# A change to a kernel

A Trainium2 kernel in raw Bass. Each change is traced through the code before it is run; then its result is given, and at the end why.

## The inputs

From the reference program:

~~~python
D_MODEL = 1024
BATCH = 1
SEQ = 256
DEPTH = 2
HEAD_DIM = 64
A_HEADS = 8
B_HEADS = 4
C_HEADS = 4
A_WIDTH = A_HEADS * HEAD_DIM
B_WIDTH = B_HEADS * HEAD_DIM
C_WIDTH = C_HEADS * HEAD_DIM
MIX_WIDTH = A_WIDTH + B_WIDTH + C_WIDTH
MOBA_BLOCK = 256
MOBA_TOPK = 3
MOBA_QCHUNK = 128
RET_CHUNK = 256
MLSTM_CHUNK = 128
PAD_MULT = 256
CONV_K = 4
RMS_EPS = 1e-6
HEAD_NORM_EPS = 1e-5
ROPE_BASE = 10000.0
SPLIT_SIZES = [A_WIDTH] * 4 + [B_WIDTH] * 4 + [C_WIDTH] * 5 + [C_HEADS, C_HEADS]
N_IN = sum(SPLIT_SIZES)
DEPTH_2 = 1
GRID_W = 64
D_MIX = D_MODEL
N_Q_HEADS = 8
N_KV_HEADS = 2
GQA_GROUP = N_Q_HEADS // N_KV_HEADS
ATTN_W = N_Q_HEADS * HEAD_DIM
KV_W = N_KV_HEADS * HEAD_DIM
LRU_W = D_MIX - ATTN_W
LRU_BLOCKS = 8
LRU_BW = LRU_W // LRU_BLOCKS
LRU_C = 8.0
CONV_W = 4
CONV_PAD_L = 2
ROPE_THETA = 10000.0
ROPE_HALF = HEAD_DIM // 2
Q_BLOCK = 128
N_EXPERTS = 32
TOP_K = 4
D_FF = D_MODEL
SWIGLU_ALPHA = 1.702
SWIGLU_LIMIT = 7.0
MOE_BLOCK = 256
NORM_EPS = 1e-5
def setup_inputs(seed=0):
    out = dict(first_inputs(seed))
    for name, value in second_inputs(seed + 1).items():
        if name != "x":
            out[name + "_2"] = value
    return out
def setup_inputs(seed=0):
    import zlib
    import numpy as np
    out = dict(_drawn_inputs(seed))
    spreads = {}
    factors = {'b_gate_2': 8.0, 'b_up_2': 24.172, 'b_down_2': 8.0}
    for name, (base, spread) in spreads.items():
        noise = np.random.default_rng([zlib.crc32(name.encode()), seed]).standard_normal(out[name].shape)
        drawn = base * np.exp(spread * noise) if base else spread * noise
        out[name] = __import__('jax').numpy.asarray(drawn.astype(out[name].dtype))
    for name, factor in factors.items():
        out[name] = (out[name] * factor).astype(out[name].dtype)
    return out
~~~

## The kernel

This version passes the check below. Parts that the changes do not touch are left out, as marked.

~~~python
from contextlib import ExitStack
import numpy as np
import concourse.bass as bass
from concourse import mybir
F32 = mybir.dt.float32
I32 = mybir.dt.int32
U32 = mybir.dt.uint32
ALU = mybir.AluOpType
ACT = mybir.ActivationFunctionType
AX = mybir.AxisListType.X
P = 128
D = 1024
S = 256
TC = S // P
KC = D // P
HD = 64
# ... lines 17 to 21 left out
E = 32
TOPK = 4
T = 32
# ... lines 25 to 39 left out
EXPERT_TURNS = len(GATE_UP_LOADS) + len(DOWN_LOADS)
# ... lines 41 to 48 left out
RING = 9
RING_EXPERTS = 3
BIAS_ROUND = 4
MAX_BLOCKS = 64
PACK_DOWNS, PACK_COUNT = 64, 512
TABLE = MAX_BLOCKS + S // T
FIRST_EXPERTS = 2
# ... lines 56 to 62 left out
def spots_of_ranks():
    n = E - FIRST_EXPERTS
    pairs = n // 2
    spots = np.zeros(E, np.float32)
    spots[0:FIRST_EXPERTS] = np.arange(FIRST_EXPERTS)
    for light in range(pairs):
        inward = pairs - 1 - light
        at = inward // 2 if inward % 2 == 0 else pairs - 1 - inward // 2
        spots[FIRST_EXPERTS + light] = FIRST_EXPERTS + 2 * at
        spots[E - 1 - light] = FIRST_EXPERTS + 2 * at + 1
    return spots
def shape_constants():
# ... lines 75 to 89 left out
    for h in range(B_HEADS):
        for m0, n0, n1 in ((0, 0, 256), (128, 128, 256)):
            diff = (np.arange(n0, n1)[None, :] - (m0 + p)[:, None]).astype(f)
            dec.append(np.where(diff >= 0, np.exp(lg[h] * np.maximum(diff, 0)), 0.0) * SCALE)
# ... lines 94 to 108 left out
    t["hid_at"] = np.tile(((np.arange(MAX_BLOCKS) + HIDDEN - 1) % HIDDEN * QD).astype(f), (P, 1))
# ... lines 110 to 114 left out
    offset = np.where(e < FIRST_EXPERTS, 1000.0 * (e - FIRST_EXPERTS), e / 64.0)
# ... lines 116 to 119 left out
    at, pos = {}, 0
    for k, v in t.items():
        at[k] = (pos, v.shape[1])
        pos += v.shape[1]
    return np.concatenate([v.astype(f) for v in t.values()], 1), at
def build(nc, ins, out):
    consts_at = ins["consts_at"]
    ctx = ExitStack()
    with ctx:
# ... lines 129 to 212 left out
        n_through, packed = sb("n_through", [P, E], I32), sb("packed", [P, E], I32)
        expert_at = sb("expert_at", [P, E], I32)
        hid_at = sb("hid_at", [P, MAX_BLOCKS], I32)
        at = [0]
# ... lines 217 to 232 left out
        quarter = [slice(T * q, T * (q + 1)) for q in range(Q)]
# ... lines 234 to 254 left out
        assert len(weight_slot) == RING
# ... lines 256 to 285 left out
        dve_step = sem("dve_step")
# ... lines 287 to 289 left out
        mask_ready, gates_ready, count_ready = sem("mask_ready"), sem("gates_ready"), sem("count_ready")
# ... lines 291 to 314 left out
        def param(dst, src):
            param_loads.append((dst, src))
        row_loads = []
        for (key, n), name, pat in zip(ROWS1, ("norm_w", "conv_w", "conv_b"),
                                       ("l (c p) -> (l c) p", "l t (c p) -> (l t c) p", "l (c p) -> (l c) p")):
            r = DEPTH * COL1[key]
            row_loads.append((rows[r:r + DEPTH * n, :], ins[name].rearrange(pat, p=P)))
# ... lines 322 to 337 left out
        def _(sp):
# ... lines 339 to 345 left out
            def slot_free(turn, l):
                if turn >= SLOTS:
                    sp.wait_ge(pj_ready, l * PJ_L + (PJ_0 + 2 * (turn - SLOTS + 1)))
                elif turn in (3, 4):
                    sp.wait_ge(out_ready, l * OUT_L + (OUT_0 - 4 + turn))
                else:
                    sp.wait_ge(pj_ready, l * PJ_L + [1, 3, 5, 0, 0, 1][turn])
                sp.sem_inc(load_begun, 1)
            for l in range(DEPTH):
                w_in, w_out = ins["w_in"][l], ins["w_out"][l]
                for turn in range(LAYER_TURNS - 1):
                    slot_free(turn, l)
                    if turn < len(IN_GROUPS):
                        load_cols(turn % SLOTS, w_in, *IN_GROUPS[turn])
                    else:
                        load_cols(turn % SLOTS, w_out, 512 * (turn - len(IN_GROUPS)), 512)
                    if l == 0 and turn == 2:
                        sp.dma_start(const[:, 2 * P:], ins["consts"][:, 2 * P:]).then_inc(consts_in, 16)
                    if l == 0 and turn == 3:
# ... lines 365 to 368 left out
            for turn in range(BLOCK2_TURNS):
                slot_free(turn, DEPTH)
                if turn < len(IN2_GROUPS):
                    load_cols(turn, ins["w_in_2"][0], *IN2_GROUPS[turn])
                else:
                    load_cols(turn, ins["w_out_2"][0], 512 * (turn - len(IN2_GROUPS)), 512)
# ... lines 375 to 383 left out
            def load_of(n):
# ... lines 385 to 388 left out
                e, at = divmod(n - 4, EXPERT_TURNS)
# ... lines 390 to 402 left out
            for n in range(RING):
# ... lines 404 to 406 left out
                load_turn(slice(e, e + 1), at, n)
            def reload(one, first_n, turns):
                through, expert = {}, {}
                for n in range(first_n, first_n + turns):
                    e, at = load_of(n)
                    if e not in through:
                        through[e] = sp.value_load(n_through[0:1, one(e)], min_val=1, max_val=MAX_BLOCKS - 1)
# ... lines 414 to 423 left out
                    if n + RING < 4 + EXPERT_TURNS * (FIRST_EXPERTS - 1):
                        load_turn(slice(spot, spot + 1), at, n + RING)
                        continue
                    if spot not in expert:
                        expert[spot] = sp.value_load(expert_at[0:1, one(spot)], min_val=0, max_val=E - 1)
                    load_turn(bass.ds(expert[spot], 1), at, n + RING)
            static = lambda e: slice(e, e + 1)
            round_turns = RING_EXPERTS * EXPERT_TURNS
            rounds, rest = divmod(E * EXPERT_TURNS - RING - 4, round_turns)
            sp.wait_ge(count_ready, 5)
            reload(static, 0, 4)
            with sp.Fori(0, rounds) as turn:
                reload(lambda e: bass.ds(turn * RING_EXPERTS + e, 1), 4, round_turns)
            reload(static, 4 + rounds * round_turns, rest)
            for n, (c, h) in enumerate(((1, 0), (1, 1), (0, 1))):
                part = slice(512 * h, 512 * (h + 1))
# ... lines 440 to 443 left out
        def _(pool):
# ... lines 445 to 489 left out
            def next_hidden(j):
                at = pool.value_load(hid_at[0:1, bass.ds(j + 1, 1)], min_val=0, max_val=(HIDDEN - 1) * QD)
                pool.wait_ge(ex["ht_out"], j + 3)
                pool.wait_ge(ex["y"], j + 1)
                pool.tensor_copy(hT_sb, hT_all[:, bass.ds(at, QD)]).then_inc(ex["hs"], 1)
            pool.wait_ge(count_ready, 5)
            blocks = pool.value_load(n_total[0:1, 0:1], min_val=E, max_val=MAX_BLOCKS - 1)
# ... lines 497 to 501 left out
        def _(act):
# ... lines 503 to 509 left out
            def half_square(src, c, h, unread, at):
                part = slice(512 * h, 512 * (h + 1))
# ... lines 512 to 702 left out
            act.wait_ge(count_ready, 5)
            def turned_hidden(j, src=HTB):
                at = act.value_load(hid_at[0:1, bass.ds(j, 1)], min_val=0, max_val=(HIDDEN - 1) * QD)
                act.wait_ge(ex["ht"], j + 1)
                A(hT_all[:, bass.ds(at, QD)], src, ACT.Copy).then_inc(ex["ht_out"], 1)
            def gate_up(j):
                act.wait_ge(ex["g"], j + 1)
                act.wait_ge(ex["h"], j + 1)
                A(u_sb, UB[2 * T:4 * T, :], ACT.Copy).then_inc(ex["uc"], 1)
                act.wait_ge(ex["ht"], j + 1)
                A(xT, XTB, ACT.Copy).then_inc(ex["xt_out"], 1)
                turned_hidden(j)
                act.wait_ge(ex["gc"], j + 1)
                A(tanh_g, g_sb, ACT.Tanh, scale=SWIGLU_ALPHA / 2).then_inc(ex["eg"], 1)
            blocks = act.value_load(n_total[0:1, 0:1], min_val=E, max_val=MAX_BLOCKS - 1)
            with act.Fori(0, blocks) as j:
                gate_up(j)
# ... lines 720 to 732 left out
        def _(pe):
# ... lines 734 to 765 left out
            for l in range(DEPTH):
# ... lines 767 to 904 left out
                def out_rows(k, lhs, first=False, chunks=range(TC)):
                    for c in chunks:
                        for h in range(2):
                            mm(PJ[2 * c + h][:, :], lhs[:, P * c:P * (c + 1)], w_out[h][:, k, :], start=first, stop=False)
                pe.wait_ge(pj_used, l * PJ_L + 18)
                pe.wait_ge(sc_used, l * SC_L + 18)
                out_rows(0, agT[:, 0, :], first=True)
# ... lines 912 to 1085 left out
            assert sums is LB[3]
# ... lines 1087 to 1099 left out
            cols_of = [slice(QD * q, QD * (q + 1)) for q in range(Q)]
# ... lines 1101 to 1124 left out
            def down_product(slot, h, pieces=None):
                w = slot.rearrange("p (c n) -> p c n", c=4)
                for c in range(4):
                    if pieces:
                        pieces(c)
# ... lines 1130 to 1134 left out
            def biases():
                for q in range(Q):
                    of = slice(E * (q // 2), E * (q // 2 + 1))
                    i = mm(gate_up_bank(q), bsel[of, :], bias[of, 512 * (q % 2):512 * (q % 2 + 1)], start=True, stop=False,
                           skip_group_check=True)
                i.then_inc(ex["bias"], 1)
            def add_up(turn):
                for q in range(Q):
                    c = (q + turn) % 2
                    half = slice(QD * (q % 2), QD * (q % 2 + 1))
# ... lines 1145 to 1164 left out
                at = 2 * P + E * c
                mm(PJ[0][:, at:at + E], logitsT[:, P * c:P * (c + 1)], stacked, start=True, stop=True,
                   skip_group_check=True).then_inc(out_ready, 1)
            def begin_sums(n):
                c, h = n // 2, n % 2
                return mm(OUT[n][:, :], ident, x[:, c, 512 * h:512 * (h + 1)], start=True, stop=False, skip_group_check=True)
            turn_rows(0)
            first_turned = tr_n[0]
            begin_sums(0)
            turn_rows(1)
            pe.wait_ge(wr_in, 16)
            pe.wait_ge(hT0_ready, 1)
            pe.wait_ge(tr_used, first_turned)
            route(0)
            pe.wait_ge(tr_used, tr_n[0])
            route(1)
            pe.wait_ge(stacked_ready, 1)
            for c in range(TC):
                pe.wait_ge(logitsT_out, c + 1)
                turn_logits(c)
            for n in range(1, 3):
                begin_sums(n)
            pe.wait_ge(mask_ready, 1)
            before = K("tri")
            counts, totals = PJ[0], PJ[1]
            mm(counts[:, 0:E], before, mask[:, 0, :], start=True, stop=True)
            mm(counts[:, E:2 * E], ones, mask[:, 0, :], start=True, stop=False, skip_group_check=True)
            mm(counts[:, E:2 * E], before, mask[:, 1, :], start=False, stop=True, skip_group_check=True).then_inc(out_ready, 1)
            mm(totals[:, 0:E], ones, mask[:, 0, :], start=True, stop=False, skip_group_check=True)
            mm(totals[:, 0:E], ones, mask[:, 1, :], start=False, stop=True, skip_group_check=True)
            for m in range(2):
                for c in range(TC):
                    i = mm(totals[E * m:E * (m + 1), E:E + 1], mask[:, c, :], ones[:, 0:1], start=(c == 0),
                           stop=(c == TC - 1), skip_group_check=True)
            i.then_inc(out_ready, 1)
            pe.wait_ge(xn_ready, 2 * DEPTH + 3)
            pe.wait_ge(ex["sel"], 1)
            gather(GB).then_inc(ex["xs"], 1)
            pe.wait_ge(gates_ready, 1)
            b = tr2()
            for c in range(TC):
                i = tp(b[0:E, P * c:P * (c + 1)], gates[:, c, :], ident)
            i.then_inc(tr_ready, 1)
            begin_sums(3).then_inc(x_used, 1)
            pe.wait_ge(spread_ready, 1)
            b = tr2()
            mm(b[0:2 * E, 0:E], ones[0:E, 0:2 * E], spread, start=True, stop=True).then_inc(tr_ready, 1)
            pe.wait_ge(ex["xs_out"], 1)
            turn_tokens2(UB, xs_sb).then_inc(ex["xt"], 1)
            pe.wait_ge(first_ready, 1)
            pe.wait_ge(earlier_ready, 1)
            b = tr2()
            for m in range(2):
                i = mm(b[E * m:E * (m + 1), 0:1], earlier, blocks_of[0:E, :], start=True, stop=True, skip_group_check=True)
            i.then_inc(tr_ready, 1)
            b = tr2()
            for c in range(TC):
                tp(b[0:E, P * c:P * (c + 1)], place[:, c, :], ident)
            pe.wait_ge(at_spot_ready, 1)
            mm(b[0:1, S:S + E], blocks_of[0:E, :], at_spot, start=True, stop=True, skip_group_check=True)
            mm(b[0:1, S + E:S + 2 * E], K("expert_no")[0:E, :], at_spot, start=True, stop=True,
               skip_group_check=True).then_inc(tr_ready, 1)
            pe.wait_ge(bias_in, 32)
            pe.wait_ge(ex["xt_out"], 1)
            pe.wait_ge(ex["bsel"], 1)
            biases()
            pe.wait_ge(counts_0, 1)
            expert_0 = pe.value_load(n_block0[0:1, 0:1], min_val=1, max_val=S // T)
            pe.wait_ge(zeroed, 3)
            pe.wait_ge(tables_ready, 1)
            pe.wait_ge(placeT_ready, 1)
            b = tr2()
            for n, src in enumerate((placeT, gatesT)):
                for c in range(TC):
                    o = TABLE * (2 * n + c)
                    i = mm(b[:, o:o + TABLE], src[:, P * c:P * (c + 1)], of_expert[0:E, :], start=True, stop=True,
                           skip_group_check=True)
            i.then_inc(tr_ready, 1)
            pe.sem_inc(ex["y"], 1)
            def turn_hidden(dst=HTB):
# ... lines 1245 to 1257 stand in the diff
                pe.wait_ge(ex["h"], j + 1)
                turn_tokens2(XTB, xs_sb)
                turn_hidden().then_inc(ex["ht"], 1)
                pe.wait_ge(ex["bsel"], j + 2)
                pe.wait_ge(ex["gc"], j + 1)
# ... lines 1263 to 1269 stand in the diff
                for c in range(TC):
                    i = tp(XGB[:, P * c:P * (c + 1)], selg[:, c, :], ident)
                i.then_inc(ex["gt"], 1)
                pe.wait_ge(ex["y_out"], j + 1)
                pe.sem_inc(banks_clear, 1)
                add_up(0).then_inc(ex["sum"], 1)
                pe.wait_ge(ex["xt_out"], last + 1)
                pe.wait_ge(ex["ht_out"], last + 1)
                pe.wait_ge(ex["hs"], j + 1)
                down_product(weights(4), 0).then_inc(down_used, 1)
# ... lines 1280 to 1311 stand in the diff
            for c in range(TC):
                for h in range(2):
                    i = mm(OUT[2 * c + h][:, :], gates_down[:, P * c:P * (c + 1)], bdown[:, 512 * h:512 * (h + 1)],
                           start=False, stop=False, skip_group_check=True)
# ... lines 1316 to 1325 stand in the diff
            pe.wait_ge(ex["ht_out"], blocks + 1)
            pe.wait_ge(ex["h"], blocks + 1)
            pe.sem_inc(banks_clear, 1)
            turn_hidden(LAST_HTB).then_inc(ex["ht"], 1)
            def arrived_piece(c):
                pe.wait_ge(last_in[c], 16)
            with pe.Fori(0, count) as b:
                down(blocks, last + b, lambda t: arrived_load(E * EXPERT_TURNS - EXPERT_TURNS + t), arrived_piece)
            pe.wait_ge(ex["y_out"], blocks + 1)
            pe.wait_ge(ex["gt_out"], blocks + 1)
            add_up(0).then_inc(ex["sum"], 1)
            pe.wait_ge(ex["sum"], blocks + 1)
            add_up(1).then_inc(ex["out"], 1)
        @block.vector
        def _(v):
            tt, ts, stt = v.tensor_tensor, v.tensor_scalar, v.scalar_tensor_tensor
            def bc(a, n):
                return a.unsqueeze(2).to_broadcast([a.shape[0], a.shape[1], n])
            for c in range(TC):
                v.wait_ge(x_in[c], 16 * (TC - c))
                v.sem_inc(x_ready, 1)
            st = Steps(v, dve_step)
            n_sq, n_pow, n_tr = [0], [0], [1]
            def powered(i):
                i.then_inc(pow_arg, 1)
                n_pow[0] += 1
                v.wait_ge(pow_res, n_pow[0])
            def tr2():
                n_tr[0] += 1
                v.wait_ge(tr_ready, n_tr[0])
                return TR[n_tr[0] % 2]
            def tr2_done(i):
                i.then_inc(tr_used, 1)
            def mean_square(c):
                n_sq[0] += 1
                v.wait_ge(sq_ready, n_sq[0])
                stt(out=small[:, c:c + 1], in0=small[:, 64 + 2 * c:65 + 2 * c], scalar=RMS_EPS,
                    in1=small[:, 65 + 2 * c:66 + 2 * c], op0=ALU.add, op1=ALU.add).then_inc(pow_arg, 1)
            def normalised(c):
                n_pow[0] += 1
                v.wait_ge(pow_res, n_pow[0])
                ts(xn[:, c, :], x[:, c, :], small[:, 32 + c:33 + c], None, ALU.mult).then_inc(xn_ready, 1)
            def turned_norm(c, n, norm_cols):
                b = tr2()
                tr2_done(tt(hT[:, 4 * n:4 * n + 4, P * c:P * (c + 1)], b[:, :].rearrange("p (k s) -> p k s", k=4),
                            bc(norm_cols(4 * n), P), ALU.mult))
            def norm_cols_of(l):
                return lambda k: cols_all[:, DEPTH * COL1["norm"] + KC * l + k:DEPTH * COL1["norm"] + KC * l + k + 4]
            mean_square(0)
            normalised(0)
            mean_square(1)
            v.wait_ge(tr_ready, 1)
            v.tensor_copy(cols_all[:, 0:DEPTH * N_ROWS1], TR[1][:, 0:DEPTH * N_ROWS1]).then_inc(tr_used, 1)
            normalised(1)
            v.wait_ge(tr_used, 1)
            for c in range(TC):
                for n in range(2):
                    turned_norm(c, n, norm_cols_of(0))
            for l in range(DEPTH):
                def arg(i):
                    i.then_inc(act_arg, 1)
                def result(n):
                    v.wait_ge(act_res, l * RES_L + n - 1)
                def tr(u):
                    v.wait_ge(tr_ready, l * TR_L + (u + 2))
                    return TR[u % 2]
                def tr_done(i):
                    i.then_inc(tr_used, 1)
                def sc(u):
                    v.wait_ge(sc_ready, l * SC_L + (u + 1))
                    return SC[u % 2]
                def sc_done(i):
                    i.then_inc(sc_used, 1)
                def gated(out, tanh, z):
                    return stt(out=out, in0=tanh, scalar=1.0, in1=z, op0=ALU.add, op1=ALU.mult)
                def head_norm(w, gate, ready):
                    s = small[:, 128:136]
                    flat = yBC.rearrange("p (c h) d -> p c (h d)", c=TC)
                    st.do(v.tensor_reduce(s, yBC, AX, ALU.add))
                    st.do(ts(s, s, 1.0 / HD, None, ALU.mult))
# ... lines 1406 to 1546 left out
                table = lambda n: K(n).unsqueeze(1)
                st.go(tt(rotB, rawB, table("ret_cos").to_broadcast([P, 4, S]), ALU.mult))
                a_normalise(3)
                a_gate(1)
                for c in range(2):
                    b = sc(18 + c)
                    turned = tmp.rearrange("p g d -> p (g d)").rearrange("p (c s) -> p c s", c=2)
                    sc_done(tt(turned, b[:, :].rearrange("p (c s) -> p c s", c=2),
                               table("ret_sin").to_broadcast([P, 2, S]), ALU.mult))
# ... lines 1556 to 1580 left out
                def add(c, h):
                    part = slice(512 * h, 512 * (h + 1))
# ... lines 1583 to 1600 left out
            def add_weighted(c, h):
                part = slice(512 * h, 512 * (h + 1))
# ... lines 1603 to 1673 left out
            for c in range(TC):
# ... lines 1675 to 1685 left out
                table = lambda name: K(name)[:, HD * c:HD * (c + 1)]
                st.go(tt(rot1, f, table("rope_cos").unsqueeze(1).to_broadcast([P, 10, HD]), ALU.mult))
                pairs = lambda a: a.rearrange("p h (a t i) -> p h a t i", a=2, t=2)
                sin = table("rope_sin").rearrange("p (a t i) -> p a t i", a=2, t=2)
# ... lines 1690 to 1729 left out
            def weighted(src, key, chunks, first, ready):
                for n, c in enumerate(chunks):
                    i = ts(yT[:, first + c, :], src[:, c, :], col(key, c), None, ALU.mult)
# ... lines 1733 to 1804 left out
            def add_rows(bank, n, at, last=False):
                c, part = n // 2, slice(512 * (n % 2), 512 * (n % 2 + 1))
                i = stt(out=x[:, c, part], in0=bank[:, :], scalar=small[:, at + c:at + c + 1], in1=x[:, c, part], op0=ALU.mult,
                        op1=ALU.add)
                i.then_inc(x_ready, 1) if last else st.go(i)
            for c in range(TC):
# ... lines 1811 to 1814 left out
                for n in (2 * c, 2 * c + 1):
                    v.wait_ge(out_ready, OUT_0 + OUT_L * DEPTH + 2 + n)
                    add_rows(LB[n], n, 34, last=n % 2)
# ... lines 1818 to 1821 left out
            def select(at0, at1, ready, of=K("slot_iota")[:, 0:T]):
                st2.go(ts(sel[:, 0, :], of, at0, None, ALU.is_equal))
                ts(sel[:, 1, :], of, at1, None, ALU.is_equal).then_inc(ready, 1)
# ... lines 1825 to 1842 left out
            v.tensor_copy(hid_at[:, :], K("hid_at")).then_inc(count_ready, 1)
# ... lines 1844 to 1869 left out
            select(place[:, 0, 0:1], place[:, 1, 0:1], ex["sel"], of=K("iota64")[:, 1:T + 1])
# ... lines 1871 to 1901 left out
            first = b[0:2 * E, 0:1]
            ts(slot_0, first, float(T), -1.0, ALU.mult, ALU.add).then_inc(slot0_ready, 1)
            st.go(v.tensor_copy(block_0, first))
            st.go(tt(block_1, blocks_of, first, ALU.add))
# ... lines 1906 to 1913 left out
            v.tensor_copy(expert_at[0:1, :], b[0:1, S + E:S + 2 * E]).then_inc(count_ready, 1)
            st.go(v.tensor_copy(nblk[0:1, :], b[0:1, S:S + E]))
            st.wait()
            v.wait_ge(count_ready, 2)
# ... lines 1918 to 1930 left out
            tt(n_first[:, :], ncum, nblk, ALU.subtract).then_inc(count_ready, 1)
            v.tensor_copy(n_total[:, :], ncum[:, E - 1:E]).then_inc(count_ready, 1)
            v.tensor_copy(n_through[:, :], ncum).then_inc(count_ready, 1)
            st.go(ts(packed_high[:, 1:E], nblk[:, 1:E], float(PACK_COUNT), -float(PACK_COUNT + PACK_DOWNS), ALU.mult, ALU.add))
            st.do(stt(out=packed_low[:, 1:E], in0=nblk[:, 0:E - 1], scalar=float(PACK_DOWNS - 1), in1=ncum[:, 0:E - 1],
                      op0=ALU.mult, op1=ALU.add))
            tt(packed[:, 1:E], packed_high[:, 1:E], packed_low[:, 1:E], ALU.add).then_inc(count_ready, 1)
            st.go(v.tensor_copy(gates_down, gatesT))
            st.wait()
            v.wait_ge(count_ready, 5)
# ... lines 1941 to 1945 left out
            def gate_up(j, step):
                st2 = Steps(v, dve_step, step)
                v.wait_ge(ex["xs"], j + 2)
                v.wait_ge(ex["bias"], j + 1)
                tt(as_chunks(xs_sb), by_chunk(XGB[:, 0:QD]), by_chunk(w2q), ALU.mult).then_inc(ex["xs_out"], 1)
                for c in range(TC):
                    i = ts(sel[:, c, :], iota[:, 0:T], slot_at[:, c, bass.ds(j + 2, 1)], None, ALU.is_equal)
                    i.then_inc(ex["sel"], 1) if c else st2.go(i)
                v.wait_ge(half_used, j + 1)
                of = of_expert[0:2 * E, bass.ds(j + 1, 1)].to_broadcast([2 * E, T])
                v.tensor_copy(bsel, of).then_inc(ex["bsel"], 1)
                v.wait_ge(ex["g"], j + 1)
                ts(g_sb, GB[0:2 * T, :], SWIGLU_LIMIT, None, ALU.min).then_inc(ex["gc"], 1)
                v.wait_ge(ex["uc"], j + 1)
                st2.do(ts(u_sb, u_sb, SWIGLU_LIMIT, -SWIGLU_LIMIT, ALU.min, ALU.max))
                v.wait_ge(ex["gc"], j + 1)
                st2.do(stt(out=u_sb, in0=u_sb, scalar=1.0, in1=g_sb, op0=ALU.add, op1=ALU.mult))
                v.wait_ge(ex["eg"], j + 1)
                v.wait_ge(ex["ht"], j + 1)
                stt(out=chunked(h_sb), in0=natural(tanh_g), scalar=1.0, in1=natural(u_sb), op0=ALU.add,
                    op1=ALU.mult).then_inc(ex["h"], 1)
                assert st2.n == A_STEPS, f"A_STEPS = {st2.n}"
            def down(j):
                v.wait_ge(ex["gt"], j + 1)
                v.wait_ge(ex["added"], j + 1)
                v.tensor_copy(gT, XGB[:, 0:S]).then_inc(ex["gt_out"], 1)
                for c in range(TC):
                    i = ts(selg[:, c, :], iota, slot_at[:, c, bass.ds(j + 1, 1)], slot_gate[:, c, bass.ds(j + 1, 1)], ALU.is_equal,
                           ALU.mult)
                    i.then_inc(ex["selg"], 1)
                v.wait_ge(ex["y"], j + 2)
                v.tensor_copy(y_sb, YB[:, 0:QD]).then_inc(ex["y_out"], 1)
            def number(t, one, low, high):
                return v.value_load(t[0:1, one], min_val=low, max_val=high)
            v.wait_ge(counts_0, 1)
            count = number(n_block0, slice(0, 1), 1, S // T)
            with v.Fori(0, count) as b:
                gate_up(b, b * A_STEPS + st_main)
            with v.Fori(1, E) as e:
                before_e = number(n_first, bass.ds(e - 1, 1), 0, MAX_BLOCKS - 2)
                downs = number(n_blocks, bass.ds(e - 1, 1), 1, S // T)
                first = number(n_first, bass.ds(e, 1), 0, MAX_BLOCKS - 2)
                count = number(n_blocks, bass.ds(e, 1), 1, S // T)
                with v.Fori(0, count) as b:
                    gate_up(first + b, first * A_STEPS + b * A_STEPS + st_main)
                with v.Fori(0, downs) as b:
                    down(before_e + b)
            first = number(n_first, slice(E - 1, E), 0, MAX_BLOCKS - 2)
            count = number(n_blocks, slice(E - 1, E), 1, S // T)
            with v.Fori(0, count) as b:
                down(first + b)
# ... lines 1997 to 2001 left out
            def scaled(c, h):
                part = slice(512 * h, 512 * (h + 1))
                ts(xn[:, c, part], xn[:, c, part], small[:, 32 + c:33 + c], None, ALU.mult).then_inc(xn_ready, 1)
            for n in range(4):
# ... lines 2006 to 2008 left out
                c, part = n // 2, slice(512 * (n % 2), 512 * (n % 2 + 1))
# ... lines 2010 to 2039 left out
~~~

## The check

Each version is built for the chip and then run in the instruction-level simulator with its race detector on. The run must end, and the outputs must be finite and agree with the reference within bounds. A version can fail by a data race, a semaphore race, a deadlock, NaN or inf, wrong values, a read of memory that it has not written, or a refusal by the build. The simulator fills memory that was never written with NaN and refuses most reads of bytes that still belong to an earlier tile. The race detector takes semaphore waits and drains, with what follows from them, as order. Queue order serves between TensorE's matmuls and transposes, except in the row-tile case below; on another engine it does not order a compute instruction's write after an earlier compute instruction's read, whatever the distance. It also counts as data races, when nothing orders them, two engines on one PSUM bank and 32-partition quadrant, reads included; two matmuls from different row tiles of one tiling mode into one bank and quadrant; and two Pool instructions in which different Q7 cores both read or both write the same 16 partitions, the cores being counted from each operand's start partition. A wait on an engine's compute instruction covers its earlier compute instructions. Most reads of SBUF or PSUM bytes last written under another tensor's name are refused, padding included.

## Change 1, to the kernel above

~~~diff
--- before.py
+++ after.py
@@ -1245,13 +1245,15 @@
                 for c in range(4):
                     i = tp(dst[:, 2 * T * c:2 * T * (c + 1)], h_sb[:, P * c:P * (c + 1)], ident[0:2 * T, 0:2 * T])
                 return i
-            def gate_up(downs, j, weights):
+            def gate_up(downs, j, weights, meanwhile=None):
                 pe.wait_ge(ex["xt_out"], j + 1)
                 gate_up_product(weights(0), weights(1), 0, range(4)).then_inc(half_used, 1)
                 pe.wait_ge(ex["sel"], j + 2)
                 pe.wait_ge(ex["gt_out"], downs + 1)
                 gather(XGB).then_inc(ex["xs"], 1)
                 gate_up_product(weights(2), weights(3), 1, range(4)).then_inc(ex["g"], 1)
+                if meanwhile:
+                    meanwhile()
                 pe.wait_ge(ex["y_out"], downs + 1)
                 pe.wait_ge(ex["xs_out"], j + 2)
                 pe.wait_ge(ex["ht_out"], j + 1)
@@ -1263,7 +1265,7 @@
                 pe.wait_ge(ex["uc"], j + 1)
                 pe.sem_inc(banks_clear, 1)
                 biases()
-            def down(last, j, weights, pieces=None):
+            def down(last, j, weights, pieces=None, meanwhile=None):
                 pe.wait_ge(ex["selg"], j * TC + TC)
                 pe.wait_ge(ex["xs_out"], last + 1)
                 pe.wait_ge(ex["gt_out"], j + 1)
@@ -1280,32 +1282,46 @@
                 pe.wait_ge(ex["sum"], j + 1)
                 add_up(1).then_inc(ex["added"], 1)
                 down_product(weight_slot[LAST_LOAD % RING] if pieces else weights(5), 1, pieces).then_inc(ex["y"], 1)
+                if meanwhile:
+                    meanwhile()
             def table(t, one, low, high):
                 return pe.value_load(t[0:1, one], min_val=low, max_val=high)
             def arrived_load(n, rounds=0):
                 pe.wait_ge(expert_in[n % RING], (rounds * (RING_EXPERTS * EXPERT_TURNS // RING) + (n // RING + 1)) * 16)
                 return weight_slot[n % RING]
-            def gate_up_then_down(e, one, at, rounds):
-                of_e = table(packed, one(e), 0, PACK_COUNT * (S // T) - 1)
+            def word_of(one):
+                of_e = table(packed, one, 0, PACK_COUNT * (S // T) - 1)
                 before_e = of_e & (PACK_DOWNS - 1)
                 downs = ((of_e >> 6) & (S // T - 1)) + 1
-                count = (of_e >> 9) + 1
+                return before_e, downs, (of_e >> 9) + 1
+            def gate_up_then_down(at, rounds, word, next_word=None):
+                before_e, downs, count = word
                 weights = lambda t: arrived_load(4 + EXPERT_TURNS * at + t, rounds)
                 first = before_e + downs
+                following = []
+                meanwhile = next_word and (lambda: following.append(next_word()))
                 with pe.Fori(0, count) as b:
                     gate_up(before_e, first + b, weights)
                 with pe.Fori(0, downs) as b:
-                    down(first + count, before_e + b, weights)
-                return first, count
-            static = lambda e: slice(e, e + 1)
+                    down(first + count, before_e + b, weights, meanwhile=meanwhile)
+                return following[0] if following else None
+            def word_of_1():
+                pe.wait_ge(count_ready, 5)
+                return word_of(slice(1, 2))
+            first_word = []
             with pe.Fori(0, expert_0) as b:
-                gate_up(0, b, arrived_load)
-            pe.wait_ge(count_ready, 5)
-            rounds, rest = divmod(E - 1, RING_EXPERTS)
+                gate_up(0, b, arrived_load, lambda: first_word.append(word_of_1()))
+            gate_up_then_down(0, 0, first_word[0])
+            rounds = (E - FIRST_EXPERTS) // RING_EXPERTS
+            assert rounds * RING_EXPERTS == E - FIRST_EXPERTS
+            def whole_round(turn):
+                of = [lambda at=at: word_of(bass.ds(turn * RING_EXPERTS + FIRST_EXPERTS + at, 1)) for at in range(RING_EXPERTS)]
+                word = of[0]()
+                for at in range(RING_EXPERTS):
+                    word = gate_up_then_down(1 + at, turn, word, of[at + 1] if at < RING_EXPERTS - 1 else None)
             with pe.Fori(0, BIAS_ROUND) as turn:
-                for at in range(RING_EXPERTS):
-                    gate_up_then_down(turn * RING_EXPERTS + at + 1, lambda e: bass.ds(e, 1), at, turn)
-            summed = table(n_through, static(BIAS_ROUND * RING_EXPERTS - 1), 1, MAX_BLOCKS - 1)
+                whole_round(turn)
+            summed = table(n_through, slice(BIAS_ROUND * RING_EXPERTS, BIAS_ROUND * RING_EXPERTS + 1), 1, MAX_BLOCKS - 1)
             pe.wait_ge(bdown_in, 16)
             pe.wait_ge(ex["added"], summed)
             pe.sem_inc(banks_clear, 1)
@@ -1316,10 +1332,9 @@
             i.then_inc(bias_added, 1)
             pe.wait_ge(bias_added, 1)
             with pe.Fori(BIAS_ROUND, rounds) as turn:
-                for at in range(RING_EXPERTS):
-                    gate_up_then_down(turn * RING_EXPERTS + at + 1, lambda e: bass.ds(e, 1), at, turn)
-            for at in range(rest):
-                last, count = gate_up_then_down(rounds * RING_EXPERTS + at + 1, static, at, rounds)
+                whole_round(turn)
+            before_last, downs, count = word_of(slice(E - 1, E))
+            last = before_last + downs
             blocks = last + count
             pe.wait_ge(ex["bias"], blocks + 1)
             pe.wait_ge(ex["xt_out"], blocks + 1)
~~~

### Trace

1. The diff, hunk by hunk.
 - `gate_up` on PE gains `meanwhile`, called after the `ex["g"]` increment.
 - `down` gains `meanwhile`, called after the `ex["y"]` increment.
 - `gate_up_then_down` is split. `word_of` reads and unpacks `packed`. The rest takes a ready `word`, with load index `at` and `rounds`.
 - The `count_ready` wait moves into expert 0's loop (`word_of_1`). Expert 1 is peeled off. Rounds now cover experts 2 to 31, and `summed` reads `n_through[12]`.
 - The `rest` loop goes. `last` and `count` come from `word_of(slice(E - 1, E))`.

2. Which experts run? Before: `divmod(31, 3)` = (10, 1), so rounds covered 1..30 and the rest covered 31. After: expert 1 runs first, `rounds` = 30 // 3 = 10, and the assert sees 30 == 30. Turn 0 covers 2, 3, 4; turn 5 covers 17, 18, 19; turn 9 covers 29, 30, 31. Each expert from 1 to 31 appears once, in order. The largest column is 9 * 3 + 2 + 2 = 31, inside the `[P, E]` tile `packed`.

3. Do the weight indices still match the loads? SP's `divmod(n - 4, EXPERT_TURNS)` puts expert e's group at 4 + 6(e - 1), taking six turns since `weights(0)` to `weights(5)` are used. In a round, `at` is 1..3 and the base is 4 + 6·at, with `turn` rounds of 18 loads each.
 - Turn 0, expert 2: n = 10 + t, and 4 + 6·1 = 10.
 - Turn 0, expert 4: n = 22 + t. Slot (22 + t) % 9 with count n // 9 + 1 = 3 for t = 0, the third load of slot 4.
 - Turn 5, expert 18 (at = 2): 90 + 16 = 106 = 4 + 6·17. The wait is 5·2 + 16 // 9 + 1 = 12 loads, and 106 // 9 + 1 = 12.
 - Turn 9, expert 31: 162 + 22 = 184 = 4 + 6·30. The wait is 18 + 22 // 9 + 1 = 21, and 184 // 9 + 1 = 21.
 The tail's own indices, 186 + t with t = 4 or 5, are 190 and 191, directly after 184..189. These waits name exactly the same loads as before.

4. Does the packed word mean the same thing? It is 512(nblk[e] - 1) + 64(nblk[e-1] - 1) + (ncum[e-1] - nblk[e-1]). The low six bits give expert e-1's first block, the next three give its downs less one, and the top gives expert e's count less one. `word_of` unpacks those three. For e = 31, `last` = first block of 30 plus downs of 30, which is the old returned `first`; `blocks = last + count` keeps its value, and the final `Fori(0, count)` gets expert 31's count.

5. Is `packed` complete when PE first reads it, now earlier? The visible `count_ready` increments on Vector are `hid_at` (1), `expert_at` (2), `n_first` (3), `n_total` (4), `n_through` (5) and `packed` (6). On those lines, `pe.wait_ge(count_ready, 5)` alone does not cover the sixth write, and the old position had all of expert 0's gate_up waits in front of it. What remains in front of the new position? `meanwhile` comes after `pe.wait_ge(ex["sel"], j + 2)`. At j = 0 that needs 2. The first increment is the `select(... ex["sel"] ...)` before the counts; the second is in Vector's `gate_up(0)`, issued after `tt(packed[:, 1:E], ...)`. A wait on an engine's compute instruction covers its earlier compute instructions, so the write of `packed` is ordered before the read. Column 1 lies in the written range `1:E`.

6. Can the moved wait hang? Vector finishes all the count work before its first `gate_up`, and none of that printed work needs PE's block loop beyond steps PE has issued earlier. PE has already passed `ex["sel"]` ≥ 2 by then, so `count_ready` ≥ 5 has been met. Later trips of expert 0 repeat a satisfied wait on a semaphore that only grows.

7. Are the values read inside a loop body valid after it? `expert_0` has `min_val=1` and `downs` is at least 1, so both bodies execute at least once. Every trip reloads the same column, as `turn` and `at` do not change within the inner loop, so the last trip leaves the same word. The `down` loop keeps using the current word's `first + count` and `before_e + b`, while the next word comes from a separate `value_load`. A second word is live at once, which adds a few PE registers; how many are free cannot be formed from the printed lines.

8. Python side: the body is traced once, so `following[0]` and `first_word[0]` exist. `lambda at=at:` binds each offset. With `next_word` None, `meanwhile` is None and is skipped, for expert 1 and for the third of each round. The next round begins with `of[0]()`. `static` has no remaining use in the PE lines shown.

9. The bias interlude. Before, four rounds did the downs of experts 0..11 and waited for `n_through[11]`. Now expert 1 plus twelve more do the downs of experts 0..12. `n_through[12]` is the number of blocks of experts 0..12, and `ex["added"]` rises once per down, so it is met exactly by work already issued. A leftover 11 would have left the bias matmuls unordered after the last `add_up(1)` into the `OUT` banks from another row tile; index 12 closes that. `n_through` was written before `packed` on Vector, so step 5 covers its read. The `bdown_in` and `bias_added` waits stay in place, one expert later. The load of `bdown` is left out, but PE waiting later demands nothing sooner.

10. Do the other engines still agree with PE's order? Vector runs `gate_up` of expert 0, then for e = 1..31 the gate_ups of e followed by the downs of e-1. PE performs that sequence block for block. The added `value_load`s touch no PSUM bank, and sit between matmuls whose waits are unchanged: `ex["y_out"]`, `ex["xs_out"]` and `ex["ht_out"]` after `g`, and the `banks_clear` increments as before.

11. Weighing: no certain fault appears. The riskiest new access is the early read of `packed[0, 1]`, closed by `pe.wait_ge(ex["sel"], j + 2)`. What stays open is the builder's treatment of values created in a loop body and used after it, together with register room. The forecast is that the version passes.

Verdict before the run: it passes the check (chance of passing: 86 in 100).

### Result

The version failed with a data race.

~~~text
RaceCondition: Single-core race (core 0)
READ(packed) without proper synchronization with prior op WRITE(packed) which is DVE instruction #538, but this READ is only synchronized with DVE instructions through #535.
Prior Instruction I-5184 : DVE TensorTensor wait:S[dve_step]>=312 out=[dt.int32@packed_set+1:[[32, 128], [1, 31]]] in=[dt.float32@mem2_set+485:[[1040, 128], [1, 31]], dt.float32@mem2_set+517:[[1040, 128], [1, 31]]] op=AluOpType.add  update:S[count_ready]++1
Current Instruction I-2603 :  PE TensorLoad wait:S[count_ready]>=5 out=[R[PE_tmp_load_packed_2602]] in=[dt.int32@packed_set+1:[[32, 1], [1, 1]]] 
~~~

## Trying a fix

PE's `TensorLoad` of `packed` column 1 waits for `count_ready` >= 5 and is ordered only after DVE instruction #535; the write is DVE #538, whose own update is the next increment. On Vector the printed increments are `hid_at`, `expert_at`, `n_first`, `n_total`, `n_through`, then `packed`: sixth. Step 5 wrongly relied on `ex["sel"]` >= 2 coming from Vector's `gate_up(0)`. That increment follows `v.wait_ge(ex["xs"], j + 2)`, which needs PE's `gather(XGB)`, itself behind the same `sel` wait; the second increment likely lies in a left-out earlier line. Moving the read into expert 0's loop exposed the short count. The repair must count the sixth increment, inside `word_of_1`, before every read of `packed`. The other printed waits for 5 guard earlier tables.

~~~diff
--- before.py
+++ after.py
@@ -1307,5 +1307,5 @@
                 return following[0] if following else None
             def word_of_1():
-                pe.wait_ge(count_ready, 5)
+                pe.wait_ge(count_ready, 6)
                 return word_of(slice(1, 2))
             first_word = []
~~~

Waiting for 6 orders PE after the write of `packed` itself, and all later reads of `packed` and `n_through` follow that wait in PE's program. The new risk is a deadlock, if a left-out Vector line before the sixth increment needed a later PE step; the printed lines before `packed` show none, and Vector reaches them before its first `gate_up`. A second hidden race in the moved reads or the bias interlude remains possible but less likely. Chance of passing: 90 in 100.

The patched version passed the check.

The run confirms the wait for 6: the race is gone and the moved wait does not hang in the simulator; the patched version was not run on a chip. The patch cures the fault, since it counts the increment that the write carries. It keeps the whole change and gives up only a start of that read before the sixth increment. The line that makes the second `sel` increment is not printed. Had it come after the write of `packed` on Vector, the `sel` wait would have ordered the read, and the message denies that.

## Why change 1 failed

A semaphore wait covers an engine only up to the increment it needs; the check's rules and the message both apply this. Before the change, `pe.wait_ge(ex["gc"], j + 1)` in expert 0's loop, met for block 0 only by Vector's `gate_up(0)` in the printed lines, stood before the read. On a chip, where the Trainium skill's overview says engines synchronise only through semaphores, PE could likewise load a stale word and take wrong loop counts.

The trace in hindsight. Step 5 saw that 5 misses the sixth write, then closed the doubt with `pe.wait_ge(ex["sel"], j + 2)`. The printed code excludes the producer that it named: if Vector's `gate_up(0)` supplied `sel` 2, it and PE's `gather(XGB)` would each wait for the other, yet the kernel passes.

Step 6 repeats the false order when it says that `sel` ≥ 2 means `count_ready` ≥ 5 has been met. Its conclusion that the moved wait cannot hang still holds in the patched version's run. Step 9 leans on step 5 for its read of `n_through`, but that read needs no such cover: the wait for 5 already reaches the increment that the write of `n_through` carries. Step 11 names the right access but the wrong closing line. The load indices and counts in steps 2 to 4 recount correctly.

To carry over. When a read of another engine's compute write moves ahead of waits that used to precede it, some wait still ahead of it must reach, directly or through other engines' waits, the increment carried by that write, or one carried by a later compute instruction of the writer's engine, or one carried by a drain of that engine or following that drain. Before another semaphore is taken as cover, check which increment meets that wait, and whether its supposed producer is itself waiting on the consumer.
